# A change to a kernel

A Trainium2 kernel in Tile for eight cores. Each change is traced through the code before it is run; then its result is given, and at the end why.

## The inputs

From the reference program:

~~~python
D_MODEL = 2048
BATCH = 1
SEQ = 256
DEPTH = 2
DEC_BATCH = 1
DEC_SEQ = 512
PAST_LEN = 128
HEAD_DIM = 64
N_HEADS_TOTAL = D_MODEL // HEAD_DIM
H_C = N_HEADS_TOTAL // 4
H_A = (N_HEADS_TOTAL - H_C) // 2
H_B = N_HEADS_TOTAL - H_C - H_A
KV_A = H_A // 4
KV_B = H_B // 4
KV_C = H_C // 4
C_PATTERNS = ((128, 1), (512, 4), (2048, 16))
N_C_GROUPS = len(C_PATTERNS)
D_MIX = (H_A + H_B + H_C) * HEAD_DIM
BLOCK = 128
WIN_A = 128
GRID_W = 64
ROPE_THETA = 10000.0
T5_BUCKETS = 32
T5_MAX_DISTANCE = 1024
N_BIAS_HEADS = H_A + N_C_GROUPS * H_C
RMS_EPS = 1e-6
NEG_INF = -1e30
SPLIT_SIZES = (
    H_A * HEAD_DIM, KV_A * HEAD_DIM, KV_A * HEAD_DIM, H_A * HEAD_DIM,
    H_B * HEAD_DIM, KV_B * HEAD_DIM, KV_B * HEAD_DIM, H_B * HEAD_DIM,
    N_C_GROUPS * H_C * HEAD_DIM, N_C_GROUPS * KV_C * HEAD_DIM, N_C_GROUPS * KV_C * HEAD_DIM, H_C * HEAD_DIM,
)
D_IN_PROJ = sum(SPLIT_SIZES)
kernel_name = "hybrid_parallel_group_encoder"
_drawn_inputs = setup_float32
def setup_float32(seed: int = 0) -> dict:
    key = jax.random.key(0)
    ks = jax.random.split(key, 13)
    f32 = jnp.float32
    return {
        "x_prompt": jax.random.normal(ks[0], (BATCH, SEQ, D_MODEL), f32),
        "x_sample": jax.random.normal(ks[1], (DEC_BATCH, DEC_SEQ, D_MODEL), f32),
        "ln_g": 1.0 + 0.05 * jax.random.normal(ks[2], (DEPTH, D_MODEL), f32),
        "w_in": jax.random.normal(ks[3], (DEPTH, D_MODEL, D_IN_PROJ), f32) * D_MODEL ** -0.5,
        "q_norm_a": 1.0 + 0.05 * jax.random.normal(ks[4], (DEPTH, HEAD_DIM), f32),
        "k_norm_a": 1.0 + 0.05 * jax.random.normal(ks[5], (DEPTH, HEAD_DIM), f32),
        "sink_a": 0.5 * jax.random.normal(ks[6], (DEPTH, H_A), f32),
        "q_norm_b": 1.0 + 0.05 * jax.random.normal(ks[7], (DEPTH, HEAD_DIM), f32),
        "k_norm_b": 1.0 + 0.05 * jax.random.normal(ks[8], (DEPTH, HEAD_DIM), f32),
        "q_norm_c": 1.0 + 0.05 * jax.random.normal(ks[9], (DEPTH, HEAD_DIM), f32),
        "k_norm_c": 1.0 + 0.05 * jax.random.normal(ks[10], (DEPTH, HEAD_DIM), f32),
        "rel_bias": 0.1 * jax.random.normal(ks[11], (T5_BUCKETS, N_BIAS_HEADS), f32),
        "w_out": jax.random.normal(ks[12], (DEPTH, D_MIX, D_MODEL), f32) * D_MIX ** -0.5,
    }
def setup_float32(seed=0):
    import zlib
    import numpy as np
    out = dict(_drawn_inputs(seed))
    spreads = {}
    factors = {'ln_g': 6.004,
     'q_norm_a': 8.0,
     'k_norm_a': 8.0,
     'sink_a': 8.0,
     'q_norm_b': 8.0,
     'k_norm_b': 8.0,
     'q_norm_c': 8.0,
     'k_norm_c': 8.0,
     'rel_bias': 8.0}
    for name, (base, spread) in spreads.items():
        noise = np.random.default_rng([zlib.crc32(name.encode()), seed]).standard_normal(out[name].shape)
        drawn = base * np.exp(spread * noise) if base else spread * noise
        out[name] = jnp.asarray(drawn.astype(out[name].dtype))
    for name, factor in factors.items():
        out[name] = (out[name] * factor).astype(out[name].dtype)
    return out
def setup_inputs():
    return {k: jnp.asarray(v).astype(jnp.bfloat16) for k, v in setup_float32(0).items()}
~~~

## The kernel

This version passes the check below. Parts that the changes do not touch are left out, as marked.

~~~python
# ... lines 1 to 5 stand in the diff
import concourse.bass as bass
from concourse import mybir
dt = mybir.dt
ALU = mybir.AluOpType
ACTF = mybir.ActivationFunctionType
AX = mybir.AxisListType
F32, F32R, F16, BF = dt.float32, dt.float32r, dt.float16, dt.bfloat16
ALL = [list(range(8))]
EPS = 1e-6
NEG = -1e30
TOK = 768
NCH = 16
S_U2 = 1.0 / 64.0
S_MIX = 1.0 / 16.0
# ... lines 20 to 37 left out
def _consts():
    c = {}
    cols = []
    for d in range(-3, 4):
        for t in range(-WT, WT + 1):
            r = abs(4 * t + d)
            cols.append((4 * t + d, None if r <= 64 else (33 if r <= 128 else 32)))
    gc = [(4 * t, None if abs(t) <= 64 else 32) for t in range(-64, 65)]
    gc += [(4 * t, None if t % 4 == 0 else 32) for t in range(-127, 129)]
    c["oh"] = _onehot(cols, 34).astype(ml_dtypes.bfloat16)
    c["ohg"] = _onehot(gc, 34).astype(ml_dtypes.bfloat16)
# ... lines 49 to 90 left out
def kernel(tc, ins, outs):
# ... lines 92 to 98 left out
    cj = pid // 6
    half = within(pid - (pid // 2) * 2, 0, 1)
    ab_base = hi * 1920
    cst = {k: nc.inline_tensor(v, name="cst_" + k) for k, v in _consts().items()}
    cst = {k: (v.ap() if hasattr(v, "ap") and callable(v.ap) else v) for k, v in cst.items()}
    SB = tc.tile_pool(name="sb", bufs=1)
# ... lines 105 to 111 stand in the diff
        st = es_.enter_context(ST)
        nc.scalar.preload_act_table_set("natural_log_exp_and_others")
        id32 = sb.tile([128, 128], F32, name="id32", tag="id32")
        nc.sync.dma_start(out=id32[:], in_=cst["ident"][:, :])
        id16 = sb.tile([128, 128], F16, name="id16", tag="id16")
        idb = sb.tile([128, 128], BF, name="idb", tag="idb")
        nc.vector.tensor_copy(out=id16[:], in_=id32[:])
        nc.vector.tensor_copy(out=idb[:], in_=id32[:])
        xs = ins["x_prompt"].rearrange("o (i r) c -> r (o i) c", r=4), ins["x_sample"].rearrange("o (i r) c -> r (o i) c", r=4)
        XR = ins["x_prompt"].rearrange("o (i a b) c -> b (o i) a c", a=2, b=2), ins["x_sample"].rearrange("o (i r) c -> (o i) r c", r=4)
        glr = sb.tile([16, 128], BF, name="glr", tag="glr")
        nc.scalar.dma_start(out=glr[:], in_=ins["ln_g"][0].rearrange("(t p) -> t p", p=128))
        xn = []
        for c in range(2):
# ... lines 126 to 130 left out
            t = st.tile([128, 6, 1024], BF, name="xn", tag="xn", bufs=2)
# ... lines 132 to 137 left out
        nc.gpsimd.dma_start(out=flags[:], in_=cst["flags"][bass.ds(pid, 1), :, :].rearrange("o p f -> (o p) f"))
        rbs = sb.tile([34, 6], BF, name="rbs", tag="rbs")
        nc.gpsimd.dma_start(out=rbs[32:34, :], in_=cst["neg"][:, :])
        with nc.allow_non_contiguous_dma(reason="small"):
            nc.gpsimd.dma_start(out=rbs[0:32, 0:3], in_=ins["rel_bias"][:, bass.ds(rem * 3, 3)])
            for g in range(3):
                nc.gpsimd.dma_start(out=rbs[0:32, 3 + g:4 + g], in_=ins["rel_bias"][:, bass.ds(12 + 8 * g + pid, 1)])
        jf = sb.tile([128, 128], BF, name="jf", tag="jf")
        nc.sync.dma_start(out=jf[:], in_=cst["flip"][:, :])
        bo32 = wk.tile([128, 128], F32, name="bo32", tag="bo32", bufs=1)
        nc.sync.dma_start(out=bo32[:], in_=cst["bones"][:, :])
        j16 = sb.tile([128, 128], F16, name="j16", tag="j16")
        nc.gpsimd.tensor_copy(out=j16[:], in_=jf[:])
        nt = sb.tile([14, 128], BF, name="nt", tag="nt")
        for i, n in enumerate(("k_norm_a", "k_norm_b", "k_norm_c", "q_norm_a", "q_norm_b", "q_norm_c")):
            nc.gpsimd.dma_start(out=nt[2 * i:2 * i + 2, :].rearrange("l (d p) -> l d p", d=2), in_=ins[n][:, :].unsqueeze(1).to_broadcast([2, 2, 64]))
        nc.gpsimd.dma_start(out=nt[12:14, :], in_=ins["ln_g"][1][bass.ds(pid * 256, 256)].rearrange("(t p) -> t p", p=128))
        pg = px.tile([128, 16], BF, name="pg", tag="aux")
# ... lines 156 to 158 left out
        u1 = up.tile([128, NCH, TOK], F32R, name="u1", tag="u1", offset=0)
        ms4 = sb.tile([128, 6, 4], F32, name="ms4", tag="ms4")
        def xt_chunk(c):
            for k in range(4):
                kt = c * 4 + k
                if kt % 2:
                    ps = px.tile([128, TOK], BF, name="pst", tag="aux")
                else:
                    ps = pb.tile([128, TOK], BF, name="pst", tag="sc")
                for b in range(6):
                    nc.tensor.transpose(ps[:, b * 128:(b + 1) * 128], xn[c][:, b, k * 128:(k + 1) * 128], idb[:])
                if kt % 2:
                    nc.vector.tensor_scalar(out=u1[:, kt, :], in0=ps[:], scalar1=glf[:, kt:kt + 1], scalar2=None, op0=ALU.mult)
                else:
                    nc.scalar.activation(out=u1[:, kt, :], in_=ps[:], func=ACTF.Copy, scale=glf[:, kt:kt + 1])
        def xs_chunk(c):
            for b in range(6):
                if b % 3 == 1:
                    junk = st.tile([128, 512], BF, name="junkd", tag="junkd", bufs=2)
                    nc.vector.tensor_tensor_reduce(out=junk[:], in0=xn[c][:, b, :], in1=xn[c][:, b, :], scale=1.0, scalar=0.0, op0=ALU.mult, op1=ALU.add, accum_out=ms4[:, b, c:c + 1])
# ... lines 179 to 204 left out
        RT = []
        qgain, kgain = [], []
        kty = within(jj - cj, 0, 1)
        def rope_load(l):
            out = []
            for nm, N, gains in (("k", 384, kgain), ("q", TOK, qgain)):
                for cs, g in (("cos", 0), ("sin", 1)):
                    P = 64 if nm == "q" else 128
                    if l == 0:
                        t = sb.tile([128, N], F32, name=f"rt{nm}{cs}{l}", tag=f"rt{nm}{cs}")
                        b = t
                    else:
                        t = sb.tile([128, 2 * N], F16, name=f"rt{nm}{cs}{l}", tag=f"rt{nm}{cs}")
                        b = wk.tile([128, TOK], F32, name="rtb", tag="w768")
                    src = cst[cs][bass.ds(kty, 1), :, bass.ds(half * 384, 384)] if nm == "k" else cst[cs][bass.ds(hi, 1), 0:64, :]
                    nc.sync.dma_start(out=b[:P, :N], in_=src.rearrange("o p t -> (o p) t"))
                    out.append((t, b, P, N, gains, l, g))
            return out
        w_in, w_out = ins["w_in"], ins["w_out"]
        def load_w(l, hook=None):
# ... lines 225 to 242 left out
            def ld(i, eng):
                t = sb.tile([128, NCH, 128], BF, name=f"w{l}_{i}", tag="w", bufs=5)
                for d0, c0, n in pieces[i]:
                    eng.dma_start(out=t[:, :, d0:d0 + n], in_=W[:, :, bass.ds(c0, n)])
                wts[i] = t
            wo = sb.tile([128, 8, 2, 256], BF, name=f"wo{l}", tag="wo")
            ab = w_out[l][0:1536, bass.ds(pid * 256, 256)].rearrange("(r s) c -> s r c", s=192)
            cc_ = w_out[l][1536:2048, bass.ds(pid * 256, 256)].rearrange("(r s) c -> s r c", s=64)
            def ld_rest(i):
                if i < 3:
                    ld((4, 5, 7)[i], nc.sync)
                else:
                    nc.sync.dma_start(out=wo[:, :, 0, :], in_=ab[0:128])
                    nc.sync.dma_start(out=wo[0:64, :, 1, :], in_=ab[128:192])
                    nc.sync.dma_start(out=wo[64:128, :, 1, :], in_=cc_)
            for i in (0, 1, 2):
                ld(i, nc.sync)
            if hook is not None:
                RT.append(rope_load(0))
            ld(3, nc.sync)
# ... lines 263 to 271 stand in the diff
        def load_tables():
            with nc.allow_non_contiguous_dma(reason="small"):
                for l in range(2):
                    sk = sb.tile([128, 3], BF, name=f"skb{l}", tag=f"skb{l}")
                    nc.sync.dma_start(out=sk[:], in_=ins["sink_a"][l:l + 1, bass.ds(rem * 3, 3)].to_broadcast([128, 3]))
                    SKB.append(sk)
# ... lines 278 to 280 left out
            def win(o, P, D, J):
                v = LD[o:o + D * 256].rearrange("(o d j) -> o d j", o=1, j=256)[:, :, 0:J]
                a = list(list(x) for x in v.ap)
                return bass.AP(v.tensor, v.offset, [[1, P]] + a[1:])
# ... lines 285 to 294 left out
        weights = load_w(0, load_tables)
# ... lines 296 to 302 left out
        nc.vector.tensor_scalar(out=ones_s[:], in0=ones32[:], scalar1=1.0 / (16 * 2048), scalar2=None, op0=ALU.mult)
        pn = px.tile([128, 14], BF, name="pn", tag="aux")
# ... lines 305 to 307 left out
        def load_sinks():
            with nc.allow_non_contiguous_dma(reason="small"):
                for l in range(2):
                    sk = SKB[l]
                    s2 = sb.tile([128, 3], F32, name=f"sk{l}", tag=f"sk{l}")
                    nc.vector.tensor_scalar(out=s2[:], in0=sk[:], scalar1=flags[:, 0:1], scalar2=flags[:, 2:3], op0=ALU.mult, op1=ALU.add)
                    s3 = sb.tile([128, 3], F32, name=f"nsk{l}", tag=f"nsk{l}")
                    nc.vector.tensor_scalar(out=s3[:], in0=s2[:], scalar1=-1.0, scalar2=None, op0=ALU.mult)
                    sinks.append((s2, s3))
            gl2f = sb.tile([128, 2], F32, name="gl2f", tag="gl2f")
            nc.vector.tensor_scalar(out=gl2f[:], in0=nvf[:, 12:14], scalar1=S_U2, scalar2=None, op0=ALU.mult)
# ... lines 319 to 321 left out
        for l in range(2):
            nv = {n: nvf[:, 2 * i + l:2 * i + l + 1] for i, n in enumerate(("ka", "kb", "kc", "qa", "qb", "qc"))}
            ga = sb.tile([128, 2], F32, name=f"qg{l}", tag=f"qg{l}")
            t1 = wk.tile([128, 2], F32, name="t1", tag="tiny")
            nc.vector.tensor_scalar(out=t1[0:64, 0:1], in0=nv["qa"][0:64], scalar1=flags[0:64, 0:1], scalar2=-0.125, op0=ALU.mult, op1=ALU.mult)
            nc.vector.tensor_scalar(out=t1[0:64, 1:2], in0=nv["qb"][0:64], scalar1=flags[0:64, 1:2], scalar2=-0.125, op0=ALU.mult, op1=ALU.mult)
            nc.vector.tensor_tensor(out=ga[0:64, 0:1], in0=t1[0:64, 0:1], in1=t1[0:64, 1:2], op=ALU.add)
            nc.vector.tensor_scalar(out=ga[64:128, 0:1], in0=nv["qc"][64:128], scalar1=-0.125, scalar2=None, op0=ALU.mult)
            nc.vector.stream_shuffle(out=ga[:, 1:2], in_=ga[:, 0:1], mask=SWAP)
            qgain.append(ga)
            ka = sb.tile([128, 2], F32, name=f"kg{l}", tag=f"kg{l}")
            t3 = wk.tile([128, 3], F32, name="t3", tag="tiny3")
            for i, n in enumerate(("ka", "kb", "kc")):
                nc.vector.tensor_scalar(out=t3[:, i:i + 1], in0=nv[n], scalar1=flags[:, 3 + i:4 + i], scalar2=None, op0=ALU.mult)
            nc.vector.reduce_sum(out=ka[:, 0:1], in_=t3[:], axis=AX.X)
            nc.vector.stream_shuffle(out=ka[:, 1:2], in_=ka[:, 0:1], mask=SWAP)
            kgain.append(ka)
        def rope_scale(l, loaded, which):
            for t, b, P, N, gains, l_, gi in loaded[2 * which:2 * which + 2]:
                g = gains[l_][:, gi:gi + 1]
                nc.scalar.activation(out=t[:P, 0:N], in_=b[:P, :N], func=ACTF.Copy, scale=g[:P, :])
        def stats(pss, s):
# ... lines 344 to 347 left out
            for ps, a, b in pss:
                nc.vector.tensor_scalar(out=eb[:, a:b], in0=ps[0:1, :b - a], scalar1=EPS, scalar2=EPS * s * s, op0=ALU.add, op1=ALU.mult)
                nc.scalar.activation(out=rb[:, a:b], in_=ps[:, :b - a], func=ACTF.Ln, scale=s * s, bias=epb[:])
            nc.scalar.activation(out=rb[:], in_=rb[:], func=ACTF.Exp, scale=-0.5)
            return eb, rb
        def stats0():
            ms = sb.tile([128, 6], F32, name="ms", tag="ms")
            nc.vector.reduce_sum(out=ms[:], in_=ms4[:], axis=AX.X)
            dg = wk.tile([128, 6, 128], F32R, name="dg", tag="sqr")
            for b in range(6):
                nc.vector.tensor_scalar(out=dg[:, b, :], in0=id32[:], scalar1=ms[:, b:b + 1], scalar2=1.0 / 2048, op0=ALU.mult, op1=ALU.mult)
            pss = []
            for a, b in ((0, 256), (256, TOK)):
                ps = px.tile([128, 512], F32, name="msb", tag="aux")
                nc.tensor.matmul(ps[:, :b - a], onesr[:], dg[:, a // 128:b // 128, :].rearrange("p b t -> p (b t)"), start=True, stop=True)
                pss.append((ps, a, b))
# ... lines 364 to 366 left out
        late = es_.enter_context(tc.tile_pool(name="late", bufs=1, reuse_waits="tile"))
        xres = sb.tile([128, 2, TOK], F32, name="xres", tag="xres")
        def load_res():
            xo = wk.tile([128, 6, 256], BF, name="xo", tag="rr")
            cs = bass.ds(pid * 256, 256)
# ... lines 372 to 374 left out
            for t in range(2):
                ps = px.tile([128, TOK], BF, name="pst", tag="aux")
                for b in range(6):
                    nc.tensor.transpose(ps[:, b * 128:(b + 1) * 128], xo[:, b, t * 128:(t + 1) * 128], idb[:])
                nc.vector.tensor_copy(out=xres[:, t, :], in_=ps[:])
        def casts(l, wt, eng):
            if l:
                return lambda kt: wt[:, kt, :]
            wr = []
            for q in range(4):
                t = wk.tile([128, 4, 128], F32R, name="wr", tag="wr", bufs=5)
                eng.tensor_copy(out=t[:], in_=wt[:, q * 4:q * 4 + 4, :])
                wr.append(t)
# ... lines 388 to 394 stand in the diff
        def proj(l, wt, u, eng, lw=None):
# ... lines 396 to 402 stand in the diff
                        yield None
                yield (acc[:, :b - a], a, b)
        def chain(gens):
            prev = None
            for g in gens:
                for _ in range(5):
                    if prev is not None:
                        next(prev, None)
                    next(g)
                    yield
                if prev is not None:
                    drain(prev)
                prev = g
            for _ in prev:
                yield
        def drain(g):
            for _ in g:
                pass
        def rev(ap):
# ... lines 422 to 424 left out
            return bass.AP(v.tensor, v.offset + 127, a)
        def normed_g(l, pieces, ebrow, cosg, sing, dst, teng):
            N, P = TOK, 64
            RD = F32 if l == 0 else F16
            sq = wk.tile([128, TOK], F32R, name="sq", tag="sqr")
            raw = wk.tile([128, TOK], RD, name="raw", tag="w768")
            r = wk.tile([128, TOK], F32, name="r", tag="rr")
            def ssq(a, b):
                ps = px.tile([128, 512], F32, name="pss", tag="aux")
                nc.tensor.matmul(ps[:, :b - a], bones[:], sq[:, a:b], start=True, stop=False)
                nc.tensor.matmul(ps[:, :b - a], onesr[0:1, :], ebrow(a, b), start=False, stop=True)
                nc.scalar.activation(out=r[:, a:b], in_=ps[:, :b - a], func=ACTF.Ln)
            pend = None
            for piece in pieces:
# ... lines 439 to 441 left out
                if piece is not None:
                    ps, a, b = piece
                    nc.scalar.activation(out=sq[:, a:b], in_=ps, func=ACTF.Square)
                    nc.scalar.copy(out=raw[:, a:b], in_=ps)
                    pend = (a, b)
                yield
            ssq(*pend)
            yield
            r2 = r if l == 0 else wk.tile([128, TOK], F16, name="r2", tag="rr")
            t1 = wk.tile([128, TOK], RD, name="t1q", tag="w768")
            teng.tensor_tensor(out=t1[:P, :N], in0=raw[:P, :N], in1=cosg[:P, :N], op=ALU.mult)
            sh = wk.tile([128, TOK], RD, name="sh", tag="sqr")
            nc.vector.stream_shuffle(out=sh[:P, :N], in_=raw[:P, :N], mask=SWAP)
            nc.vector.tensor_tensor(out=sh[:P, :N], in0=sh[:P, :N], in1=sing[:P, :N], op=ALU.mult)
            nc.vector.tensor_tensor(out=t1[:P, :N], in0=t1[:P, :N], in1=sh[:P, :N], op=ALU.add)
            nc.scalar.activation(out=r2[:, :N], in_=r[:, :N], func=ACTF.Exp, scale=-0.5)
            yield
            blk = lambda ap: ap.rearrange("p (b c) -> p b c", c=128)
            nc.vector.tensor_tensor(out=rev(dst[:P]), in0=blk(t1[:P, :N]), in1=blk(r2[:P, :N]), op=ALU.mult)
            nc.vector.scalar_tensor_tensor(out=rev(dst[P:128]), in0=blk(raw[P:128, :N]), scalar=qgain[l][P:128, 0:1], in1=blk(r2[P:128, :N]), op0=ALU.mult, op1=ALU.mult)
# ... lines 462 to 468 stand in the diff
            QD = F32R if l == 0 else F16
            ckg, skg, cqg, sqg = [x[0] for x in rts]
            kA = sb.tile([128, 384], KD, name=f"kA{l}", tag="kA")
            kB = sb.tile([64, 384], KD, name=f"kB{l}", tag="kB")
            vA = sb.tile([128, 384], F16, name=f"vA{l}", tag="vA")
            vB = sb.tile([128, 384], F16, name=f"vB{l}", tag="vB")
            qt = [late.tile([128, TOK], QD, name=f"qt{i}_{l}", tag=f"qt{i}") for i in range(3)]
            sg = [late.tile([128, TOK], F16, name=f"sg{i}_{l}", tag=f"sg{i}") for i in range(2)]
            def do_q(i, ceng, teng, lw=None):
                return normed_g(l, proj(l, wts[3 + i], u, ceng, lw), lambda a, b: eb[0:1, a:b], cqg, sqg, qt[i][:], teng)
            def do_g(i, ceng):
                gr = wk.tile([128, TOK], F16, name="gr", tag="w768")
                for piece in proj(l, wts[6 + i], u, ceng):
                    if piece is not None:
                        ps, a, b = piece
                        nc.vector.tensor_tensor(out=gr[:, a:b], in0=ps, in1=rb[:, a:b], op=ALU.mult)
                    yield
                gc = wk.tile([128, TOK], F16, name="gc", tag="w768")
                nc.vector.tensor_scalar(out=gc[:], in0=gr[:], scalar1=-40.0, scalar2=None, op0=ALU.max)
                yield
                ge = wk.tile([128, TOK], F32, name="ge", tag="rr")
                nc.scalar.activation(out=ge[:], in_=gc[:], func=ACTF.Exp, scale=-1.0)
                nc.scalar.activation(out=ge[:], in_=ge[:], func=ACTF.Ln, bias=1.0)
                gs = wk.tile([128, TOK], F16, name="gs", tag="rr")
                nc.scalar.activation(out=gs[:], in_=ge[:], func=ACTF.Exp, scale=-1.0)
                yield
                nc.vector.tensor_tensor(out=sg[i][:], in0=gr[:], in1=gs[:], op=ALU.mult)
                yield
            tab, tabp, tg, tgp = TABS
            fl = lambda ap: ap.rearrange("p a b -> p (a b)")
            TB = lambda i, r: fl(tab[:, 7 * i + 3 - r:7 * i + 7 - r, :])
            TP = lambda i, b: fl(tabp[:, 7 * i + 2 - 2 * b:7 * i + 6 - 2 * b, :])
            kd = dr.tile([8, 192, 384], KD, name=f"kd{l}", tag=f"kd{l}")
            vall = late.tile([128, 8, 576], F16, name=f"vall{l}", tag="vall")
            ET = mybir.EngineType
            with tc.collective(replica_groups=ALL, shared_outs=[kd[:], vall[:]], sems=2) as cc:
                with tc.manual_schedule(engines={ET.PE, ET.DVE, ET.Activation, ET.Pool}):
# ... lines 506 to 508 left out
                    pss, s_u = get_stats()
                    if l == 0:
                        rope_scale(l, rts, 0)
                    def kv_in(acc):
                        sq = wk.tile([128, TOK], F32R, name="sq", tag="sqr")
                        raw = wk.tile([128, TOK], KD, name="raw", tag="w768")
                        nc.scalar.activation(out=sq[:, 0:384], in_=acc, func=ACTF.Square)
                        nc.scalar.copy(out=raw[:, 0:384], in_=acc)
                        return sq, raw
                    def kv_rope(raw, P):
                        t1 = wk.tile([128, TOK], KD, name="t1q", tag="w768")
                        nc.vector.tensor_tensor(out=t1[:P, 0:384], in0=raw[:P, 0:384], in1=ckg[:P, 0:384], op=ALU.mult)
                        sh = wk.tile([128, TOK], KD, name="sh", tag="sqr")
                        nc.vector.stream_shuffle(out=sh[:P, 0:384], in_=raw[:P, 0:384], mask=SWAP)
                        nc.vector.tensor_tensor(out=sh[:P, 0:384], in0=sh[:P, 0:384], in1=skg[:P, 0:384], op=ALU.mult)
                        nc.vector.tensor_tensor(out=t1[:P, 0:384], in0=t1[:P, 0:384], in1=sh[:P, 0:384], op=ALU.add)
                        return t1
                    def kv_ssq(sq):
                        ps = px.tile([128, 512], F32, name="pss", tag="aux")
                        nc.tensor.matmul(ps[:, 0:384], bones[:], sq[:, 0:384], start=True, stop=False)
                        nc.tensor.matmul(ps[:, 0:384], onesr[0:1, :], eb[0:1, hsl], start=False, stop=True)
                        r = wk.tile([128, TOK], F32, name="r", tag="rr")
                        nc.scalar.activation(out=r[:, 0:384], in_=ps[:, 0:384], func=ACTF.Ln)
                        r2 = r if l == 0 else wk.tile([128, TOK], F16, name="r2", tag="rr")
                        nc.scalar.activation(out=r2[:, 0:384], in_=r[:, 0:384], func=ACTF.Exp, scale=-0.5)
# ... lines 534 to 536 left out
                    rbk = wk.tile([128, 384], F32, name="rbk", tag="rbk", bufs=1)
# ... lines 538 to 541 left out
                    t0 = kv_rope(raw0, 128)
                    nc.vector.tensor_tensor(out=kA[:], in0=t0[:, 0:384], in1=r0[:, 0:384], op=ALU.mult)
                    n = cc.remote_dma_broadcast_einops(kd[:, 0:128, :], kA[:], remote_sem=cc.sems[0], repeat="R p c -> S R p c")
                    sq1, raw1 = kv_in(a1)
                    q0g = do_q(0, None, nc.vector, lws[3])
                    r1 = kv_ssq(sq1)
                    next(q0g)
                    nc.vector.tensor_tensor(out=vB[64:128, :], in0=raw1[64:128, 0:384], in1=rbk[64:128, :], op=ALU.mult)
                    t1 = kv_rope(raw1, 64)
                    nc.vector.tensor_tensor(out=kB[:], in0=t1[:64, 0:384], in1=r1[:64, 0:384], op=ALU.mult)
                    n += cc.remote_dma_broadcast_einops(kd[:, 128:192, :], kB[:], remote_sem=cc.sems[0], repeat="R p c -> S R p c")
                    nc.vector.tensor_tensor(out=vA[:], in0=a2, in1=rbk[:], op=ALU.mult)
                    if l == 0:
                        rope_scale(l, rts, 1)
                    next(q0g)
                    next(q0g)
                    vs = sb.tile([128, 3, 192], F16, name=f"vs{l}", tag="vs")
                    pv = px.tile([128, 3, 192], F16, name="pv", tag="aux")
# ... lines 560 to 563 left out
                    nv_ = cc.remote_dma_broadcast_einops(vall[:], vs[:].rearrange("p a b -> p (a b)"), remote_sem=cc.sems[1], repeat="R p c -> S p R c")
                    if l == 0:
                        nc.gpsimd.tensor_copy(out=tabp[64:128, 0:27, :], in_=tab[64:128, 1:28, 0:64])
                        nc.gpsimd.tensor_copy(out=tabp[0:64], in_=tab[0:64, :, 64:128])
                        for b in range(2):
# ... lines 569 to 572 left out
                            TPC.append(t)
                    next(q0g)
                    next(q0g)
                    g0g = do_g(0, nc.vector)
                    for _ in range(5):
                        next(q0g, None)
                        next(g0g)
                    drain(q0g)
                cc.wait_inc(cc.sems[0], n, acquire=[kd[:]])
                cc.wait_inc(cc.sems[1], nv_, acquire=[vall[:]])
            ktt = late.tile([128, 3, TOK], QD, name=f"kt_{l}", tag="kt")
            kt = [ktt[:, i, :] for i in range(3)]
            V = late.tile([128, 6, 6, 64], F16, name=f"V{l}", tag="V")
            KB = ktt[:].bitcast(F32) if l == 0 else ktt[:]
            sdc = hi * 2 + 4
            for i in range(3):
                x64 = within((rem * 3 + i) // 4, 0, 2) * 64
# ... lines 590 to 599 stand in the diff
                    vsrc = vall[:, bass.ds(hi * 2 + h_, 1), :].rearrange("p o (b c) -> p (o b) c", c=192)
                    nc.gpsimd.tensor_copy(out=V[:, h_ * 3:h_ * 3 + 3, i, :], in_=vsrc[:, :, bass.ds(x64, 64)])
                vsrc = vall[:, bass.ds(sdc + h_, 1), :].rearrange("p o (b c d) -> p (o b) c d", c=3, d=64)
                nc.gpsimd.tensor_copy(out=V[:, h_ * 3:h_ * 3 + 3, 3:6, :], in_=vsrc)
            if l == 0:
                gl2f_.append(load_sinks())
            ev = [0]
            class Unit:
# ... lines 608 to 610 left out
                def A(self):
                    nq, pw, strips, nkb, vmap, ph, mt, qc0, snk, mix = self.a
                    self.p = wk.tile([128, 1024], F16, name="p", tag="p", bufs=4)
                    self.den = wk.tile([128, 2], F32, name="den", tag="den", bufs=8)
                    self.nm = wk.tile([128, 2], F32, name="nm", tag="nm", bufs=8)
                    self.same = sum(len(x[2]) for x in strips) != nq
                    if self.same:
                        m0 = wk.tile([128, 2], F32, name="m0", tag="m0", bufs=8)
                    exps = []
                    gi = 0
                    for si, (mms, bias, groups) in enumerate(strips):
                        s = pb.tile([128, 512], F32, name="s", tag="sc")
                        for c0, n, qb, i, ks in mms:
                            p0 = (i // 3) * 64
                            nc.tensor.matmul(s[:, c0:c0 + n], qt[i % 3][p0:p0 + 64, qb * 128:qb * 128 + 128], kt[i % 3][p0:p0 + 64, ks:ks + n], start=True, stop=True)
                        for (jq, c0, w, pc), bs in zip(groups, bias):
                            sv = s[:, c0:c0 + w]
                            if len(bs.shape) == 3:
                                sv = sv.rearrange("p (a b) -> p a b", a=bs.shape[1])
                            if self.same:
                                acc = m0[:, 0:1] if si == 0 else self.nm[:, 0:1]
                                init = -NEG if si == 0 else m0[:, 0:1]
                            else:
                                acc = self.nm[:, gi:gi + 1]
                                init = -NEG if snk is None else snk[1]
                            nc.vector.tensor_tensor_reduce(out=sv, in0=bs, in1=sv, scale=1.0, scalar=init, op0=ALU.add, op1=ALU.min, accum_out=acc)
                            exps.append((s, jq, c0, w, pc, gi))
                            gi += 1
                    for s, jq, c0, w, pc, g in exps:
                        nc.scalar.activation(out=self.p[:, pc:pc + w], in_=s[:, c0:c0 + w], func=ACTF.Exp, bias=self.nm[:, jq:jq + 1], scale=-1.0, accum_out=self.den[:, g:g + 1])
                    if snk is not None:
                        self.es = wk.tile([128, 2], F32, name="es", tag="es", bufs=8)
                        nc.scalar.activation(out=self.es[:, 0:nq], in_=self.nm[:, 0:nq], func=ACTF.Exp, bias=snk[0])
                def C(self):
                    nq, pw, strips, nkb, vmap, ph, mt, qc0, snk, mix = self.a
                    den = self.den
                    if snk is not None:
                        nc.vector.tensor_tensor(out=den[:, :nq], in0=den[:, :nq], in1=self.es[:, :nq], op=ALU.add)
                    elif self.same:
                        nc.vector.tensor_tensor(out=den[:, 0:1], in0=den[:, 0:1], in1=den[:, 1:2], op=ALU.add)
                    ri = wk.tile([128, 2], F32, name="ri", tag="ri", bufs=8)
                    nc.vector.reciprocal(out=ri[:, :nq], in_=den[:, :nq])
                    self.dg = wk.tile([128, 2, 128], F16, name="dgh", tag="dgh", bufs=3)
                    for jq in range(nq):
                        nc.vector.tensor_scalar(out=self.dg[:, jq, :], in0=j16[:], scalar1=ri[:, jq:jq + 1], scalar2=None, op0=ALU.mult)
                def D(self):
# ... lines 657 to 659 left out
                    self.pt = wk.tile([128, 6, 256], F16, name="pt", tag="pt", bufs=2)
                    per = 512 // Q
                    for k0 in range(0, nkb, per):
                        kn = min(per, nkb - k0)
                        pp = px.tile([128, 512], F32, name="pp", tag="aux")
# ... lines 665 to 674 left out
                def E(self):
                    nq, pw, strips, nkb, vmap, ph, mt, qc0, snk, mix = self.a
                    Q = nq * 128
                    y = px.tile([128, 256], F32, name="y", tag="aux")
                    nmm = len(vmap)
                    for m, (k, blk, slot, q0, q1) in enumerate(vmap):
                        nc.tensor.matmul(y[ph:ph + 64, q0:q1], V[:, blk, slot, :], self.pt[:, k, q0:q1], start=m == 0, stop=m == nmm - 1)
                    mc = qc0 - 256 if qc0 >= 256 else qc0
# ... lines 683 to 689 stand in the diff
                        if t < n:
                            units[t].A()
                        if 0 <= t - 1 < n:
                            units[t - 1].C()
                        if 0 <= t - 3 < n:
# ... lines 695 to 702 stand in the diff
                    Unit(2, 512, [([(0, 512, 2 + r, i, 256)], [TB(i, r)], [(r - 2 * pr, 0, 512, (r - 2 * pr) * 512)]) for r in (2 * pr, 2 * pr + 1)], 4,
                         [(k, 2 + k, i, 0, 256) for k in range(4)], (i % 2) * 64, i // 2, 256 + pr * 256, SK(i), mixS) for pr in range(2)]
            def ab_p(i):
                return Unit(2, 256, [([(b * 256, 256, b, i, 0) for b in range(2)], [TP(i, b) for b in range(2)], [(b, b * 256, 256, b * 256) for b in range(2)])], 2,
                     [(k, k, i, 0, 256) for k in range(2)], (i % 2) * 64, i // 2, 0, SK(i), mixP)
            def c_s(r, post=None):
# ... lines 709 to 714 left out
            mixS = late.tile([128, 2, 512], F16, name=f"mixS{l}", tag="mixS")
            mixP = late.tile([128, 2, 256], F16, name=f"mixP{l}", tag="mixP")
            mall = up.tile([128, 8, 2, TOK], F16, name=f"mall{l}", tag=f"mall{l}", offset=0)
            box = []
            cnt = []
            def send(k):
                def f():
                    cc = box[0]
                    out, src = ((mall[:, :, 0, 256:TOK], mixS[:, 0, :]), (mall[:, :, 1, 256:TOK], mixS[:, 1, :]), (mall[:, :, :, 0:256], mixP[:]))[k]
                    pat = "R p t -> S p R t" if k < 2 else "R p a t -> S p R a t"
                    cnt.append(cc.remote_dma_broadcast_einops(out, src, remote_sem=cc.sems[k], repeat=pat))
                return f
# ... lines 727 to 745 stand in the diff
        rope_scale(1, rts1, 1)
# ... lines 747 to 753 stand in the diff
            for pi, (c0, c1, mx_) in enumerate(SP):
                N = c1 - c0
# ... lines 756 to 764 stand in the diff
                        sq = wk.tile([128, 512], F32R, name="sq", tag="sqr")[:]
                    elif t == 0:
                        sq2 = wk.tile([128, 512], F32R, name="sq2", tag="w768")
                        sq = sq2[:, 0:256]
                    else:
# ... lines 770 to 787 stand in the diff
            pss = []
            for a, b in ((256, TOK), (0, 256)):
                ps = px.tile([128, 512], F32, name="msb", tag="aux")
# ... lines 791 to 812 stand in the diff
                cc.wait_inc(cc.sems[b], n, acquire=[oall[:, :, b, :]])
        for b in (2, 3, 4, 5, 0, 1):
            if b >= 2:
                nc.sync.dma_start(out=os_[1][b - 2].rearrange("i (s c) -> i s c", s=8), in_=oall[:, :, b, :])
            else:
                for rl in range(2):
                    nc.scalar.dma_start(out=os_[0][2 * b + rl].rearrange("i (s c) -> i s c", s=8), in_=oall[rl * 64:rl * 64 + 64, :, b, :])
~~~

## The check

Each version is built for the chip and then run in the instruction-level simulator with its race detector on. The run must end, and the outputs must be finite and agree with the reference within bounds. A version can fail by a data race, a semaphore race, a deadlock, NaN or inf, wrong values, a read of memory that it has not written, or a refusal by the build. The simulator fills memory that was never written with NaN and refuses most reads of bytes that still belong to an earlier tile. Tile gives a tile its slot at its first write; tiles of one tag take their slots in the order in which the code first writes them, while other ready work may be reordered; a deadlock over slots is found when the kernel is built.

## Change 1, to the kernel above

~~~diff
--- before.py
+++ after.py
@@ -1,5 +1,4 @@
 import contextlib
-import itertools
 import math
 import numpy as np
 import ml_dtypes
@@ -105,7 +104,7 @@
     UP = tc.tile_pool(name="up", bufs=1)
     ST = tc.tile_pool(name="st", bufs=1)
     WK = tc.tile_pool(name="wk", bufs=2)
-    PB = tc.tile_pool(name="pb", bufs=5, space=bass.MemoryType.PSUM)
+    PB = tc.tile_pool(name="pb", bufs=3, space=bass.MemoryType.PSUM)
     PX = tc.tile_pool(name="px", bufs=3, space=bass.MemoryType.PSUM)
     DR = tc.tile_pool(name="dr", bufs=1, space=bass.MemoryType.DRAM)
     with SB as sb, UP as up, WK as wk, PB as pb, PX as px, DR as dr, contextlib.ExitStack() as es_:
@@ -263,9 +262,6 @@
             if hook is not None:
                 hook()
             ld(6, nc.sync)
-            if l:
-                for i in range(4):
-                    ld_rest(i)
             return wts, wo, ld_rest
         TABS = []
         SKB = []
@@ -388,7 +384,7 @@
             return lambda kt: wr[kt // 4][:, kt % 4, :]
         def mm_kv(lw, u, k0=0, k1=NCH, acc=None):
             if acc is None:
-                acc = pb.tile([128, 512], F32, name="acc", tag="sc")
+                acc = pb.tile([128, 512], F32, name="acc", tag="acc", bufs=2)
             for kt in range(k0, k1):
                 nc.tensor.matmul(acc[:, 0:384], lw(kt), u[:, kt, bass.ds(half * 384, 384)], start=kt == 0, stop=kt == NCH - 1)
             return acc
@@ -396,7 +392,7 @@
             if lw is None:
                 lw = casts(l, wt, eng)
             for a, b in ((256, TOK), (0, 256)):
-                acc = pb.tile([128, 512], F32, name="acc", tag="sc")
+                acc = pb.tile([128, 512], F32, name="acc", tag="acc", bufs=2)
                 for kt in range(NCH):
                     nc.tensor.matmul(acc[:, :b - a], lw(kt), u[:, kt, a:b], start=kt == 0, stop=kt == NCH - 1)
                     if kt in ((5, 10) if a else (7,)):
@@ -462,7 +458,18 @@
             yield
         gl2f_ = []
         TPC = []
-        def layer(l, u, weights, get_stats, rts):
+        def early0(wo, mall, accs):
+            for t in range(2):
+                for r in range(8):
+                    nc.tensor.matmul(accs[t][:], wo[:, r, 0, t * 128:(t + 1) * 128], mall[:, r, 0, 256:TOK], start=r == 0, stop=False)
+                    if r % 4 == 3:
+                        yield
+        def early1(wo, mall, accs):
+            for b in range(4):
+                for r in range(8):
+                    nc.tensor.matmul(accs[b // 2][:, b % 2 * 256:b % 2 * 256 + 256], mall[:, r, 0, 256 + b * 128:384 + b * 128], wo[:, r, 0, :], start=r == 0, stop=False)
+                yield
+        def layer(l, u, weights, get_stats, rts, early):
             wts, wo, ld_rest = weights
             hsl = bass.ds(half * 384, 384)
             KD = F32 if l == 0 else F16
@@ -590,10 +597,9 @@
                 nc.sync.dma_start(out=KB[0:64, i, :].rearrange("p (h t) -> p h t", h=2), in_=kd[bass.ds(hi * 2, 2), bass.ds(x64, 64), :].rearrange("h r t -> r h t"))
             for h_ in range(2):
                 lk = nc.sync.dma_start(out=KB[64:128, :, h_ * 384:h_ * 384 + 384], in_=kd[bass.ds(sdc + h_, 1), :, :].rearrange("o (x r) t -> r (o x) t", x=3))
-            if l == 0:
-                with tc.issue_after(lk.ins if hasattr(lk, "ins") else lk):
-                    for i in range(4):
-                        ld_rest(i)
+            with tc.issue_after(lk.ins if hasattr(lk, "ins") else lk):
+                for i in range(4):
+                    ld_rest(i)
             for h_ in range(2):
                 for i in range(3):
                     x64 = within((rem * 3 + i) // 4, 0, 2) * 64
@@ -683,7 +689,7 @@
                     nc.vector.scalar_tensor_tensor(out=mix[ph:ph + 64, mt, mc:mc + Q], in0=y[ph:ph + 64, 0:Q], scalar=S_MIX, in1=sg[mt][ph:ph + 64, qc0:qc0 + Q], op0=ALU.mult, op1=ALU.mult)
                     if self.post is not None:
                         self.post()
-            def run_units(units, t0, t1, filler, nf):
+            def run_units(units, t0, t1, fillers):
                 n = len(units)
                 with tc.manual_schedule(engines={mybir.EngineType.PE, mybir.EngineType.DVE, mybir.EngineType.Activation}):
                     for t in range(t0, t1):
@@ -695,8 +701,9 @@
                             units[t - 3].E()
                         if 0 <= t - 2 < n:
                             units[t - 2].D()
-                        for _ in range(nf[t - t0]):
-                            next(filler, None)
+                        for gen, nf in fillers:
+                            for _ in range(nf[t - t0] if t - t0 < len(nf) else nf[-1]):
+                                next(gen, None)
             SK = lambda i: (sinks[l][0][:, i:i + 1], sinks[l][1][:, i:i + 1])
             def ab_s(i):
                 return [
@@ -727,19 +734,22 @@
             units = ab_s(0) + [ab_p(0)] + ab_s(1) + [ab_p(1)] + ab_s(2) + [c_s(r, send(1) if r == 3 else None) for r in range(4)] + [c_p(), ab_p(2)]
             units[-1].post = send(2)
             te = nc.gpsimd if l == 0 else nc.vector
-            f = itertools.chain(g0g, chain([do_q(1, nc.gpsimd, te), do_q(2, nc.gpsimd, te), do_g(1, nc.gpsimd)]))
-            run_units(units, 0, 8, f, (3, 3, 5, 3, 3, 2, 1, 1))
-            with tc.manual_schedule(engines={mybir.EngineType.PE, mybir.EngineType.DVE, mybir.EngineType.Activation}):
-                drain(f)
+            f = chain([do_q(1, nc.gpsimd, te), do_q(2, nc.gpsimd, te), do_g(1, nc.gpsimd)])
+            run_units(units, 0, 8, [(g0g, (1,)), (f, (0, 3, 5, 3, 2, 2, 1, 1) if l == 0 else (3, 3, 2, 3, 2, 2, 1, 1))])
             with tc.collective(replica_groups=ALL, shared_outs=[mall[:]], sems=3) as cc:
                 box.append(cc)
                 units[5].post = send(0)
-                run_units(units, 8, len(units) + 3, None, (0,) * 16)
+                run_units(units, 8, 11, [(f, (2,))])
                 cc.wait_inc(cc.sems[0], cnt[0], acquire=[mall[:, :, 0, 256:TOK]])
+                accs = [pb.tile([128, 512], F32, name="acc", tag="acc", bufs=2) for _ in range(2)]
+                ef = early(wo, mall, accs)
+                run_units(units, 11, len(units) + 3, [(ef, (1,))])
+                with tc.manual_schedule(engines={mybir.EngineType.PE}):
+                    drain(ef)
                 cc.wait_inc(cc.sems[1], cnt[1], acquire=[mall[:, :, 1, 256:TOK]])
                 cc.wait_inc(cc.sems[2], cnt[2], acquire=[mall[:, :, :, 0:256]])
-            return wo, mall
-        wo, mall = layer(0, u1, weights, stats0, RT[0])
+            return wo, mall, accs
+        wo, mall, accs = layer(0, u1, weights, stats0, RT[0], early0)
         load_res()
         rts1 = rope_load(1)
         rope_scale(1, rts1, 0)
@@ -747,7 +757,7 @@
         weights1 = load_w(1)
         u2 = up.tile([128, 8, 2, TOK], F16, name="u2", tag="u2", offset=24576)
         pall = wk.tile([128, TOK], F32, name="pall", tag="w768")
-        with tc.collective(replica_groups=ALL, shared_outs=[u2[:], pall[:]], sems=2) as cc:
+        with tc.collective(replica_groups=ALL, shared_outs=[u2[:], pall[:]], sems=3) as cc:
             ns = []
             SP = ((256, TOK, "mixS"), (0, 256, "mixP"))
             ul, sqs = [], []
@@ -756,9 +766,14 @@
                 u2l = late.tile([128, 2, N], F16, name=f"u2l{pi}", tag=mx_)
                 ul.append(u2l)
                 for t in range(2):
-                    acc = pb.tile([128, 512], F32, name="acc", tag="sc")
-                    for k in range(16):
-                        nc.tensor.matmul(acc[:, :N], wo[:, k // 2, k % 2, t * 128:(t + 1) * 128], mall[:, k // 2, k % 2, c0:c1], start=k == 0, stop=k == 15)
+                    if pi == 0:
+                        acc = accs[t]
+                        for r in range(8):
+                            nc.tensor.matmul(acc[:], wo[:, r, 1, t * 128:(t + 1) * 128], mall[:, r, 1, c0:c1], start=False, stop=r == 7)
+                    else:
+                        acc = px.tile([128, 512], F32, name="accp", tag="aux")
+                        for k in range(16):
+                            nc.tensor.matmul(acc[:, :N], wo[:, k // 2, k % 2, t * 128:(t + 1) * 128], mall[:, k // 2, k % 2, c0:c1], start=k == 0, stop=k == 15)
                     nc.vector.scalar_tensor_tensor(out=xres[:, t, c0:c1], in0=acc[:, :N], scalar=1.0 / S_MIX, in1=xres[:, t, c0:c1], op0=ALU.mult, op1=ALU.add)
                     nc.scalar.activation(out=u2l[:, t, :], in_=xres[:, t, c0:c1], func=ACTF.Copy, scale=gl2f_[0][:, t:t + 1])
                     if pi == 0:
@@ -770,18 +785,19 @@
                         sq = sq2[:, 256:512]
                     nc.vector.tensor_tensor(out=sq[:, :N], in0=xres[:, t, c0:c1], in1=xres[:, t, c0:c1], op=ALU.mult)
                     sqs.append(sq)
+                n = cc.remote_dma_broadcast_einops(u2[:, :, :, c0:c1], u2l[:], remote_sem=cc.sems[pi], repeat="R p a t -> S p R a t")
+                ns.append((n, c0, c1))
+            part = wk.tile([16, TOK], F32, name="part", tag="rr")
             for pi, (c0, c1, mx_) in enumerate(SP):
                 N = c1 - c0
-                part = wk.tile([16, 512], F32, name="part", tag="rr")
                 ps = px.tile([128, 512], F32, name="pss", tag="aux")
                 for t in range(2):
                     nc.tensor.matmul(ps[:, :N], onesr[:], sqs[2 * pi + t][:, :N], start=t == 0, stop=t == 1)
-                nc.vector.tensor_copy(out=part[:, :N], in_=ps[0:16, :N])
-                n = cc.remote_dma_broadcast_einops(u2[:, :, :, c0:c1], ul[pi][:], remote_sem=cc.sems[pi], repeat="R p a t -> S p R a t")
-                n += cc.remote_dma_broadcast_einops(pall[:, c0:c1], part[:, :N], remote_sem=cc.sems[pi], repeat="R p c -> S (R p) c")
-                ns.append((n, c0, c1))
+                nc.vector.tensor_copy(out=part[:, c0:c1], in_=ps[0:16, :N])
+            n2 = cc.remote_dma_broadcast_einops(pall[:], part[:], remote_sem=cc.sems[2], repeat="R p c -> S (R p) c")
             for pi, (n, c0, c1) in enumerate(ns):
-                cc.wait_inc(cc.sems[pi], n, acquire=[u2[:, :, :, c0:c1], pall[:, c0:c1]])
+                cc.wait_inc(cc.sems[pi], n, acquire=[u2[:, :, :, c0:c1]])
+            cc.wait_inc(cc.sems[2], n2, acquire=[pall[:]])
         def stats1():
             pallr = wk.tile([128, TOK], F32R, name="pallr", tag="sqr")
             nc.vector.tensor_copy(out=pallr[:], in_=pall[:])
@@ -791,22 +807,27 @@
                 nc.tensor.matmul(ps[:, :b - a], ones_s[:], pallr[:, a:b], start=True, stop=True)
                 pss.append((ps, a, b))
             return pss, S_U2
-        wo, mall = layer(1, u2[:].rearrange("p r a t -> p (r a) t"), weights1, stats1, rts1)
+        wo, mall, accs = layer(1, u2[:].rearrange("p r a t -> p (r a) t"), weights1, stats1, rts1, early1)
         oall = up.tile([128, 8, 6, 256], BF, name="oall", tag="oall", offset=24576)
         os_ = outs[0].rearrange("o (i r) c -> r (o i) c", r=4), outs[1].rearrange("o (i r) c -> r (o i) c", r=4)
         xf = late.tile([128, 6, 256], BF, name="xf", tag="kt")
         with tc.collective(replica_groups=ALL, shared_outs=[oall[:]], sems=6) as cc:
             ns = []
             for b in (2, 3, 4, 5, 0, 1):
-                ps = px.tile([128, 256], F32, name="pso", tag="aux")
-                for k in range(16):
-                    nc.tensor.matmul(ps[:], mall[:, k // 2, k % 2, b * 128:(b + 1) * 128], wo[:, k // 2, k % 2, :], start=k == 0, stop=k == 15)
+                if b >= 2:
+                    ps = accs[(b - 2) // 2][:, b % 2 * 256:b % 2 * 256 + 256]
+                    for r in range(8):
+                        nc.tensor.matmul(ps, mall[:, r, 1, b * 128:(b + 1) * 128], wo[:, r, 1, :], start=False, stop=r == 7)
+                else:
+                    ps = px.tile([128, 256], F32, name="pso", tag="aux")[:]
+                    for k in range(16):
+                        nc.tensor.matmul(ps, mall[:, k // 2, k % 2, b * 128:(b + 1) * 128], wo[:, k // 2, k % 2, :], start=k == 0, stop=k == 15)
                 xt = px.tile([128, 256], F32, name="xt", tag="aux")
                 for t in range(2):
                     nc.tensor.transpose(xt[:, t * 128:(t + 1) * 128], xres[:, t, b * 128:(b + 1) * 128], id32[:])
                 xs_ = wk.tile([128, 256], F32, name="xs_", tag="rr")
                 nc.scalar.copy(out=xs_[:], in_=xt[:])
-                nc.vector.scalar_tensor_tensor(out=xf[:, b, :], in0=ps[:], scalar=1.0 / S_MIX, in1=xs_[:], op0=ALU.mult, op1=ALU.add)
+                nc.vector.scalar_tensor_tensor(out=xf[:, b, :], in0=ps, scalar=1.0 / S_MIX, in1=xs_[:], op0=ALU.mult, op1=ALU.add)
                 n = cc.remote_dma_broadcast_einops(oall[:, :, b, :], xf[:, b, :], remote_sem=cc.sems[b], repeat="R p c -> S p R c")
                 ns.append((b, n))
             for b, n in ns:
~~~

### Trace

1. Hunks in order.
 - The `itertools` import goes.
 - `PB` drops from 5 to 3 buffers.
 - `load_w` no longer runs `ld_rest` when `l` is 1. `layer` runs it for both layers after the KB loads.
 - `mm_kv` and `proj` take PSUM tag `acc` (`bufs=2`) instead of `sc`.
 - New generators `early0` and `early1` do part of the output projection into `accs`.
 - `run_units` takes a list of fillers. The `chain` filler is no longer drained, and new counts apply.
 - The mix collective waits on `sems[0]` in the middle, then allocates `accs` and runs `early`.
 - The layer-0 projection finishes onto `accs[t]` with `start=False`. Its second piece moves to tag `aux`.
 - `part` becomes one `[16, TOK]` tile with its own semaphore, so `sems=3`.
 - The final projection finishes column halves of `accs` with `start=False`.

2. PSUM space. `sc` has 3 slots, `acc` 2 and `aux` 3, which makes 8 banks of 2 KiB. The chip has 8 banks, so the pools fit exactly. A `[128, 512]` F32 tile is one bank. The BF `[128, 768]` transposes are 1536 bytes, also one bank.

3. Does `sc` with 3 slots hold a unit? The printed `ab_s` units have two strips, each with one `s` live until its Exp. Two are live, so three slots suffice. The strips of `c_s` lie in left-out lines. `den` and `m0` are two columns wide, which fits two strips.

4. Does `acc` with 2 slots hold the K/V part? The reads of `a1` come in `kv_in(a1)`, before `next(q0g)`. The first `proj` tile of `q0g` can therefore take the slot of `a1`. `a2` is read by `nc.vector.tensor_tensor(out=vA[:], in0=a2, ...)`, before the `q0g` step that opens its second piece. The `mm_kv` calls are in left-out lines, so whether all three accumulators are opened together is not visible. Nothing printed forces a cycle.

5. Does removing `drain(f)` leave `f` unfinished?
 - `proj` yields 2 + 1 items for the first piece and 1 + 1 for the second, 5 in all.
 - `do_g` adds three yields, 8 in all, and writes `sg[i]` before the eighth.
 - `normed_g` writes `dst` at its eighth step.
 - `chain` therefore needs 5 × 3 + 3 = 18 calls.
 - Layer 0 gives 0+3+5+3+2+2+1+1 = 17, then 2 per trip for t = 8, 9, 10, a total of 23.
 - Layer 1 gives 3+3+2+3+2+2+1+1 = 17, then the same 6.
 - `f` ends in both layers before `accs` is made.

6. Is each filler result written before its reader?
 - `qt[1]` is written at call 8. Layer 0 has 0+3+5 = 8 by the end of t = 2, and layer 1 has 3+3+2 = 8. Unit 3, the first with head 1, runs `A` at t = 3. This is exact but enough.
 - `qt[2]` is written at call 13. Both layers have 15 by the end of t = 5, and unit 6 runs `A` at t = 6.
 - `g0g` had 5 of its 8 steps earlier and gets one at each of t = 0, 1, 2. `sg[0]` is thus written before unit 0 runs `E` at t = 3.
 - `sg[1]` is written at call 18. By the end of t = 8 there are 19, and unit 6 runs `E` at t = 9.

7. Is the early wait safe? `units[5].post = send(0)` fires in `E` at t = 8, so `cnt[0]` exists when `cc.wait_inc(cc.sems[0], cnt[0], ...)` is traced after t = 10. Each core has issued send 0 before that wait, and sends 1 and 2 are not needed for it. `early` reads only `mall[:, r, 0, 256:TOK]`, which is the acquired region. No cycle shows.

8. Are the weights and `wo` in time? `f` is built after `ld_rest`, so `wts[4]`, `wts[5]` and `wts[7]` exist when `do_q` and `do_g` index them. `wo` is written in `ld_rest(3)` before `early` reads it.

9. Layer 0 accumulation. `early0` with t = 0 issues 8 matmuls over all 512 columns of `accs[0]`, with `start` only at r = 0. t = 1 does the same in `accs[1]`. The finish runs 8 more with `start=False` and `stop=r == 7` over the same 512 columns. Each bank has one group and one `start`, so no bit is lost between the two halves and the sum has all 16 terms.

10. Layer 1 accumulation: do two groups share a bank? `early1` writes `accs[b // 2][:, b % 2 * 256:b % 2 * 256 + 256]` with `start=r == 0`.
 - b = 0: bank `accs[0]`, columns 0-255. At r = 0 the bank's bits are cleared, and the columns are written and set. r = 1..7 add.
 - b = 1: the same bank, columns 256-511, same 128 partitions. At r = 0 `start` is true again. The Trainium skill, on its PSUM page, states that a first matmul clears the written bits of the whole 2 KiB bank on the quadrants it writes, and leaves the data. The bits of columns 0-255 are now clear, while their eight-term sum still stands. r = 1..7 set only columns 256-511.
 - b = 2 and 3 repeat this in `accs[1]`.

11. Does anything restore those bits before the finish? Between `early1` and the last collective, no printed line writes `accs`. The finish starts with b = 2: `ps` is `accs[0][:, 0:256]`, and `nc.tensor.matmul(ps, mall[:, 0, 1, 256:384], wo[:, 0, 1, :], start=False, stop=False)`. The bits are clear, so r = 0 overwrites the partial sum, and r = 1..7 add to that. The eight terms from `wo[:, r, 0, :]` are gone.
 - b = 3 uses columns 256-511, whose bits are still set, so it keeps all 16 terms.
 - b = 4 loses its first half in `accs[1]`, as b = 2 did, and b = 5 is right.

12. Size of the loss. Index 0 of `wo` holds 128 of each rank's 192 A/B rows (`ab[0:128]`); index 1 holds the remaining 64 and the 64 C rows. Half of the 2048-row contraction is missing from layer 1's update for token blocks 2 and 4, which are half of the sample output. The values stay finite: no unwritten byte is read. The PE issues its matmuls in order, so this happens on every schedule.

13. The other operands. `part` is written in both column ranges before `n2` is sent. `cc.sems[2]` is awaited with `n2` and acquires `pall`, and each of the three semaphores has its own count. In the finish, `in0=ps` is an access pattern on both branches, one PSUM input beside SBUF `xs_`, which is legal on VectorE.

14. Weighing. The unseen K/V lines leave a small possibility of a slot deadlock. The fault of steps 10 and 11 is certain on every schedule, raises no error, and leaves finite output. The forecast is a run that ends with two of the four sample blocks missing half their last projection.

Verdict before the run: it gives wrong values (chance of passing: 4 in 100).

### Result

The version deadlocked.

~~~text
concourse.bass_interp.DeadlockException: Deadlock detected!
Tile raw_1929 (needed by I-1949, InstTensorCopy from kernel.py::441) is waiting for a slot of tag 'w768' of pool 'wk' (bufs=2); all of that tag's slots are held by gc_1926, gr_1831.
If the tiles on a line above must be live at the same time, raise bufs= for their tag or give some of them another tag.
Core 0, ins I-1959, InstActivation from kernel.py::646 deadlocked waiting for instruction I-1949, InstTensorCopy from kernel.py::441 to start in instruction I-1959
Core 0, ins I-1960, InstActivation from kernel.py::646 deadlocked waiting for instruction I-1959, InstActivation from kernel.py::646 to start in instruction I-1960
Core 0, ins I-1962, InstActivation from kernel.py::649 deadlocked waiting for instruction I-1960, InstActivation from kernel.py::646 to start in instruction I-1962
Core 0, ins I-1970, InstActivation from kernel.py::497 deadlocked waiting for instruction I-1962, InstActivation from kernel.py::649 to start in instruction I-1970
Core 0, ins I-1971, InstActivation from kernel.py::498 deadlocked waiting for instruction I-1970, InstActivation from kernel.py::497 to complete in instruction I-1971
Core 0, ins I-1973, InstActivation from kernel.py::500 deadlocked waiting for instruction I-1971, InstActivation from kernel.py::498 to complete in instruction I-1973
Core 0, ins I-1973, InstActivation from kernel.py::500 deadlocked waiting for instruction I-1970, InstActivation from kernel.py::497 to start in instruction I-1973
Core 0, ins I-1986, InstActivation from kernel.py::432 deadlocked waiting for instruction I-1973, InstActivation from kernel.py::500 to start in instruction I-1986
Core 0, ins I-1995, InstActivation from kernel.py::440 deadlocked waiting for instruction I-1986, InstActivation from kernel.py::432 to start in instruction I-1995
Core 0, ins I-1996, InstTensorCopy from kernel.py::441 deadlocked wa
~~~

## Trying a fix

The message, cut off at its end, concerns layer 1. Tag `w768` has 2 slots, held by `gr_1831` and `gc_1926`; `raw_1929` waits for one at the copy of line 441, I-1949. At t = 0, `(g0g, (1,))` takes only step 6 of `do_g`, which writes `gc`. Next, `f` takes 3 calls, and the third reaches `nc.scalar.copy(out=raw[:, a:b], in_=ps)`. `gc` is freed by the Exp of line 497 (I-1970), `gr` by the write of `sg[0]` after it. In the manual Activation order I-1970 stands behind I-1949 and behind unit 1's I-1959, I-1960 and I-1962, so the wait is a cycle. Layer 0 escapes because its first count for `f` is 0. A repair must finish `g0g` before `f` opens `raw`: three steps at t = 0, as the passing order had. Independently, steps 10 and 11 found that `early1` clears a live partial sum's bits; only the first group in each bank may carry `start`.

~~~diff
--- before.py
+++ after.py
@@ -468,5 +468,5 @@
             for b in range(4):
                 for r in range(8):
-                    nc.tensor.matmul(accs[b // 2][:, b % 2 * 256:b % 2 * 256 + 256], mall[:, r, 0, 256 + b * 128:384 + b * 128], wo[:, r, 0, :], start=r == 0, stop=False)
+                    nc.tensor.matmul(accs[b // 2][:, b % 2 * 256:b % 2 * 256 + 256], mall[:, r, 0, 256 + b * 128:384 + b * 128], wo[:, r, 0, :], start=r == 0 and b % 2 == 0, stop=False)
                 yield
         def layer(l, u, weights, get_stats, rts, early):
@@ -736,5 +736,5 @@
             te = nc.gpsimd if l == 0 else nc.vector
             f = chain([do_q(1, nc.gpsimd, te), do_q(2, nc.gpsimd, te), do_g(1, nc.gpsimd)])
-            run_units(units, 0, 8, [(g0g, (1,)), (f, (0, 3, 5, 3, 2, 2, 1, 1) if l == 0 else (3, 3, 2, 3, 2, 2, 1, 1))])
+            run_units(units, 0, 8, [(g0g, (3,)), (f, (0, 3, 5, 3, 2, 2, 1, 1) if l == 0 else (3, 3, 2, 3, 2, 2, 1, 1))])
             with tc.collective(replica_groups=ALL, shared_outs=[mall[:]], sems=3) as cc:
                 box.append(cc)
~~~

Steps 6, 7 and 8 of `g0g` now release `gc` and `gr` before `raw` is written, and the counts of `f` stay 17 plus 6. In `early1` the even block's first matmul clears the bank; the odd block finds its columns' bits clear, overwrites once and then adds, leaving the even sum whole for the finish. No tile is added. The remaining risk is a fault later in layer 1 or in the new collective that the deadlock hid. Chance of passing: 80 in 100.

The patched version stopped with an error in the simulator.

~~~text
concourse.bass_interp.WorkerFailure: Worker process crashed during simulation: 4 (exit code 1), 6 (exit code 1)
Worker 4 raised RuntimeError: I-2659: start=False matmul into acc_2438 outside an open accumulation group in that PSUM bank (none started, already stopped, or the data belongs to another group): missing start=True?
(The other workers' errors are in this exception's `raised`, and on stderr.)
~~~

### A second try, on top of the first

The first fault is gone: layer 1 is past the `w768` cycle. The run shows that the `early1` patch fell short. I-2659 is refused as a `start=False` matmul into `acc_2438` with no open group in its bank. The message gives no line. Layer 0 opens and stops each bank once; layer 1 shares a bank between two blocks. In the finish, b = 2 ends with `stop=r == 7`, closing the group of `accs[0]`, and b = 3 then issues `start=False` into the same bank; b = 4 and 5 repeat this. The gap of 221 numbers from the tile makes this the likely line. The other candidate is b = 1 of `early1`, whose columns no `start` has covered. The change's pairing of blocks in one bank brings both. A repair needs one group per bank: a full-width zero matmul opening it, real matmuls with both flags false, and a full-width zero matmul closing it before either half is read.

~~~diff
--- before.py
+++ after.py
@@ -465,8 +465,14 @@
                     if r % 4 == 3:
                         yield
+        zs = []
         def early1(wo, mall, accs):
+            z = wk.tile([1, 512], F16, name="zrow", tag="rbk", bufs=1)
+            nc.gpsimd.memset(z[:], 0.0)
+            zs.append(z)
             for b in range(4):
+                if b % 2 == 0:
+                    nc.tensor.matmul(accs[b // 2][:], z[:, 0:128], z[:], start=True, stop=False)
                 for r in range(8):
-                    nc.tensor.matmul(accs[b // 2][:, b % 2 * 256:b % 2 * 256 + 256], mall[:, r, 0, 256 + b * 128:384 + b * 128], wo[:, r, 0, :], start=r == 0 and b % 2 == 0, stop=False)
+                    nc.tensor.matmul(accs[b // 2][:, b % 2 * 256:b % 2 * 256 + 256], mall[:, r, 0, 256 + b * 128:384 + b * 128], wo[:, r, 0, :], start=False, stop=False)
                 yield
         def layer(l, u, weights, get_stats, rts, early):
@@ -816,7 +822,11 @@
             for b in (2, 3, 4, 5, 0, 1):
                 if b >= 2:
-                    ps = accs[(b - 2) // 2][:, b % 2 * 256:b % 2 * 256 + 256]
-                    for r in range(8):
-                        nc.tensor.matmul(ps, mall[:, r, 1, b * 128:(b + 1) * 128], wo[:, r, 1, :], start=False, stop=r == 7)
+                    acc = accs[(b - 2) // 2]
+                    if b % 2 == 0:
+                        for d in range(2):
+                            for r in range(8):
+                                nc.tensor.matmul(acc[:, d * 256:d * 256 + 256], mall[:, r, 1, (b + d) * 128:(b + d + 1) * 128], wo[:, r, 1, :], start=False, stop=False)
+                        nc.tensor.matmul(acc[:], zs[0][:, 0:128], zs[0][:], start=False, stop=True)
+                    ps = acc[:, b % 2 * 256:b % 2 * 256 + 256]
                 else:
                     ps = px.tile([128, 256], F32, name="pso", tag="aux")[:]
~~~

The opening matmul writes zeros and sets the bits of all 512 columns, so both blocks add their 16 terms, and one stop closes the bank before VectorE reads it. The zero row takes 1024 bytes in the `rbk` slot of 1536, whose printed user is finished by then. The risks are an unprinted later use of `rbk`, the simulator's view of half-width members in a full-width group, and a fault still hidden in the last collective. Chance of passing: 77 in 100.

The patched version passed the check.

The passing run confirms slots and sums together, not on a chip. The patch cures both faults but gives up `g0g`'s spreading over trips, and b = 2's read now waits for b = 3's matmuls. "must finish `g0g`" is false: a freed `w768` slot suffices, as in layer 0. "A repair needs" zero matmuls is unproven: flags allow one start and one stop per bank. `rbk`'s use rests on left-out lines.

## Why change 1 failed

The first rule comes from the stated slot rule and the message: a first write waits for a slot, and an engine in manual order cannot pass that write to reach the read that would free one. `itertools.chain(g0g, ...)` protected these lines, since it ended `g0g` before `f` took a step.

The second rule has two halves. By the Trainium skill's PSUM page, a first matmul clears the written bits of its whole bank on the quadrants it writes, so two partial sums that are live at once on the same quadrants of one bank can have at most one `start` between them, on the first matmul issued there. For matmuls issued as in this kernel, the simulator also demands that a `start=False` matmul fall inside an open group of its bank. The same page gives the last-matmul flag no effect on trn2, so this half is the check's own; the closing matmul with zeros serves it and adds nothing to the sums. By that page the sums after the first try would already be right on trn2: the second block of each bank overwrites where the bits are clear and then adds. The second try therefore answers only the check. Before the change each block had its own `pso` tile, with its own `start` and `stop`.

On a chip. The build stops while the instructions are being ordered, so no program exists and nothing reaches a chip.

The trace in hindsight. Step 6 counted when each filler result is written before its reader, and its counts hold, but it never counted the slots the two fillers hold together. No step visited `gc = wk.tile([128, TOK], F16, name="gc", tag="w768")`.

Step 14 is false in expecting a run that ends and in placing the only deadlock risk in the K/V lines. Its "raises no error" agrees with the PSUM page for a chip, but the refusal after the first try shows that it could not be taken for granted in the check.

Steps 10 to 12 describe a second fault that agrees with the skill's PSUM page. Its wrong values were not run, since the deadlock came first, and the patched version does not have it. The steps looked only at `start`. None asked what `stop=r == 7` of b = 2 means to the checker when b = 3 goes on in the same bank, or whether a `start` has to cover the columns of the second block. The patched version meets both.

To carry over. When a change interleaves two generators that formerly ran one after the other, list the tiles of each shared tag live at every trip, in emission order per engine, and compare with `bufs`, separately for each layer's step counts. When it packs two partial sums into one PSUM bank, follow both `start` and `stop` through the whole bank, not per column range.
